# A change to a kernel

A Trainium2 kernel in raw Bass. Each change is traced through the code before it is run; then its result is given, and at the end why.

## The inputs

From the reference program:

~~~python
D_MODEL = 1024
BATCH = 1
SEQ = 1024
DEPTH = 2
DEC_BATCH = 8
DEC_SEQ = 4
PAST_LEN = 8192
PAGE_SIZE = 128
N_MIXERS = 2
BRANCH = D_MODEL
HEAD_DIM = 128
N_HEADS = BRANCH // HEAD_DIM
HEAD_DK = HEAD_DIM
HEAD_DV = HEAD_DIM
CONV_W = 3
HGRN_CHUNK = 64
N_CONV_LAYERS = (DEPTH + 1) // 2
N_HGRN_LAYERS = DEPTH // 2
RMS_EPS = 1e-6
LOG_F_FLOOR = -20.0
kernel_name = "hybrid_shortconv_hgrn2_decode_step"
_drawn_inputs = setup_inputs
def setup_inputs(seed: int = 0) -> dict:
    key = jax.random.key(seed)
    ks = jax.random.split(key, 11)
    E = BRANCH
    return {
        "x_prompt": jax.random.normal(ks[0], (BATCH, SEQ, D_MODEL), jnp.float32),
        "x_sample": jax.random.normal(ks[1], (DEC_BATCH, DEC_SEQ, D_MODEL), jnp.float32),
        "state_conv": jax.random.normal(ks[2], (N_CONV_LAYERS, DEC_BATCH, CONV_W - 1, E), jnp.float32),
        "state_hgrn": 0.5 * jax.random.normal(ks[3], (N_HGRN_LAYERS, DEC_BATCH, N_HEADS, HEAD_DK, HEAD_DV), jnp.float32),
        "norm_pre": 1.0 + 0.05 * jax.random.normal(ks[4], (DEPTH, D_MODEL), jnp.float32),
        "w_in": jax.random.normal(ks[5], (DEPTH, D_MODEL, 4 * E), jnp.float32) * D_MODEL ** -0.5,
        "conv_w": jax.random.normal(ks[6], (N_CONV_LAYERS, CONV_W, E), jnp.float32) * CONV_W ** -0.5,
        "hgrn_lb_logits": 0.5 * jax.random.normal(ks[7], (N_HGRN_LAYERS, E), jnp.float32),
        "hgrn_onorm": 1.0 + 0.05 * jax.random.normal(ks[8], (N_HGRN_LAYERS, HEAD_DV), jnp.float32),
        "w_out": jax.random.normal(ks[9], (DEPTH, E, D_MODEL), jnp.float32) * E ** -0.5,
        "norm_post": 1.0 + 0.05 * jax.random.normal(ks[10], (DEPTH, D_MODEL), jnp.float32),
    }
def setup_inputs(seed=0):
    import zlib
    import numpy as np
    out = dict(_drawn_inputs(seed))
    spreads = {}
    factors = {}
    for name, (base, spread) in spreads.items():
        noise = np.random.default_rng([zlib.crc32(name.encode()), seed]).standard_normal(out[name].shape)
        drawn = base * np.exp(spread * noise) if base else spread * noise
        out[name] = __import__('jax').numpy.asarray(drawn.astype(out[name].dtype))
    for name, factor in factors.items():
        out[name] = (out[name] * factor).astype(out[name].dtype)
    return out
~~~

## The kernel

This version passes the check below. Parts that the changes do not touch are left out, as marked.

~~~python
from contextlib import ExitStack
import concourse.bass as bass
from concourse import mybir
F32 = mybir.dt.float32
F32R = mybir.dt.float32r
U8 = mybir.dt.uint8
ALU = mybir.AluOpType
ACT = mybir.ActivationFunctionType
AX = mybir.AxisListType
P = 128
HP = P // 2
D = 1024
KT = D // P
NP = 1024
NB, NS = 8, 4
NSAMP = NB * NS
T = NP + NSAMP
CH = T // 3
NCH = 3
CK = NP // P
EPS = 1e-6
# ... lines 22 to 27 stand in the diff
HALF = D // 2
HT, QT = T // 2, T // 4
NQ = 4
KH = KT // 2
PRODUCTS = ("m1", "m2", "m6", "m7", "m5", "m4", "m3")
ORDER2 = (4, 0, 5, 1, 6, 2, 8, 3, 7)
PARTS = 4
class Events:
    def __init__(self, sem, names):
        self.sem, self.names = sem, list(names)
        self.index = {n: k for k, n in enumerate(self.names)}
        self.cursor = 0
    def now(self, name):
        assert self.names[self.cursor % len(self.names)] == name, (name, self.names[self.cursor % len(self.names)])
        self.cursor += 1
        return self.sem
    def many(self, *names):
        for n in names:
            self.now(n)
        return self.sem, len(names)
    def at(self, round_, name):
        return round_ * len(self.names) + self.index[name] + 1
def build(nc, x_prompt, x_sample, state_conv, state_hgrn, norm_pre, w_in, conv_w, lb_logits, onorm,
          w_out, norm_post, y_prompt, y_sample, conv_p, conv_s, hgrn_p, hgrn_s):
    ctx = ExitStack()
    with ctx:
        def sb(name, shape, dt=F32):
            return ctx.enter_context(nc.sbuf_tensor(name, shape, dt))
        def sem(name):
            return ctx.enter_context(nc.semaphore(name))
# ... lines 58 to 74 left out
        B_OP = {"m1": operand(reg_a, 0), "m2": operand(reg_a, 1), "m6": operand(reg_a, 2), "m7": operand(reg_a, 3),
# ... lines 76 to 83 left out
        ident = sb("ident", [P, P])
        cst = sb("cst", [P, 65])
        PRE, POST, CW, LBL, ONRM = 0, 2 * KT, 4 * KT, 7 * KT, 8 * KT
        lb = sb("lb", [P, 2, KT])
        eps = sb("eps", [P, 1])
# ... lines 89 to 92 left out
        small = sb("small", [P, 48])
# ... lines 94 to 112 left out
        UL = 2 + NP
# ... lines 114 to 116 left out
        c_gate = pl.take(T)
# ... lines 118 to 137 left out
        r_am = pl.take(CK * P)
        r_kt = pl.take((CK + 1) * P)
        r_K = pl.take(T)
        r_Q, r_f, r_q, r_kr, r_vr, r_g = [pl.take(T) for _ in range(6)]
        r_vt = pl.take((CK + 1) * P)
        r_s = pl.take(CK * P)
        assert pl.at <= ARENA
# ... lines 145 to 153 stand in the diff
        kv_stk = nc.alloc_sbuf_tensor_at("kv_stacked", [P, (CK + 1) * P], F32R, offset=arena_at + 4 * CK * P)
        r_as = sb("r_as", [NSAMP, NSAMP])
# ... lines 156 to 161 stand in the diff
        o_n = [rows_at((3 + i) * D) for i in range(2)]
        o_t = rows_at(5 * D + 224 + T)
        o_g = rows_at(8 * T + 64)
        o_tr = [rows_at(8 * T + 64 + (1 + i) * D) for i in range(2)]
        assert 8 * T + 64 + 3 * D <= ARENA
        y_smp = [rows_at(5 * D), o_tr[0]]
        STAGE_AT = (5 * D + 224 + T + D, 8 * T + 64 + 2 * D)
        stage = [nc.alloc_sbuf_tensor_at(f"sample_stage{i}", [P, 2 * KT * NSAMP], F32R, offset=arena_at + 4 * at)
                 for i, at in enumerate(STAGE_AT)]
        def o_part(i, half):
            rows = (wraw[:, 0].rearrange("p k c -> p (k c)"), wraw[:, 1].rearrange("p k c -> p (k c)"), r_q, r_vr)[i]
            return rows[:, half * HALF:(half + 1) * HALF]
        bank = [ctx.enter_context(nc.psum_tensor(f"bank{i}", [P, 512], F32)) for i in range(8)]
        x1_dram = nc.dram_tensor("x1_scratch", (T, D), F32, kind="Internal").ap()
# ... lines 176 to 181 left out
        pool_ev = Events(sem("pool_ev"), ["id0", "id"] + [f"m{m}{s}" for m in MASKED for s in "abc"]
                         + [f"b{g}{s}" for g in range(3) for s in "abc"]
                         + ["d0", "d1", "d2", "e0", "e1", "e2", "qb0", "as0"])
        S_AN = Events(sem("start_act_norm"), ["sq", "sd"])
        S_AT = Events(sem("start_act_split"), ["hi"])
        S_DN = Events(sem("start_dve_norm"), ["rs", "xn"])
        S_DT = Events(sem("start_dve_split"), ["ta", "tb"])
        S_LO = Events(sem("start_dve_lo"), ["lo"])
        T_DVE = Events(sem("sums_dve"), ["t1", "t3", "t2", "l7", "l6", "l5", "t4", "l4"])
        T_ACT = Events(sem("sums_act"), ["h5", "h7", "h6", "h4"])
        S_PE = Events(sem("start_pe"), ["ta", "tb"])
        eps_set = sem("eps_set")
        K_PE, K_DVE, K_ACT = sem("const_pe"), sem("const_dve"), sem("const_act")
        F_ACT = Events(sem("first_act"), [f"g{q}" for q in range(NQ)])
        F_DVE = Events(sem("first_dve"), ["st", "cw", "a0", "a1", "a2", "last", "o"])
        W_HI = Events(sem("block_hi"), PRODUCTS)
        W_LO = Events(sem("block_lo"), ["s3", "s1", "m1", "m2", "s2", "s4", "m6", "m7", "m5", "m4", "m3"])
        M_PE = Events(sem("block_product"), [f"{m}{q}" for m in PRODUCTS for q in range(2)])
        C_ACT = Events(sem("conv_act"), [f"{s}{side}{q}" for side in "ab" for s in ("m1", "u2", "m7") for q in range(2)]
                       + ["g1", "g0"])
        PAIR = [f"c{x}{{}}{q}" for x in ("11", "22", "21") for q in range(2)]
        C_DVE = Events(sem("conv_dve"), [n.format("a") for n in PAIR] + ["u0", "u10", "u11", "st", "cw", "a0", "a1", "a2", "last"]
                       + [n.format("b") for n in PAIR[0:2]] + ["acc0"] + [n.format("b") for n in PAIR[2:]])
        O_DVE = Events(sem("conv_out_dve"), ["acc10", "acc11", "oz", "o"])
# ... lines 206 to 208 left out
        A_PO = Events(sem("out_act"), ["s0", "s1", "sd1", "sq", "sd2"])
        V_PO = Events(sem("out_dve"), ["t0", "ms", "t1", "rs", "x1", "rs2", "xn"])
        P_TR = Events(sem("turn_pe"), ["ta", "tb"])
        V_TR = Events(sem("turn_dve"), ["ga", "gb", "lo"])
        A_TR = Events(sem("turn_act"), ["hi"])
        A_P2 = Events(sem("out2_act"), ["s0", "s1", "sd1"])
        V_P2 = Events(sem("out2_dve"), ["t0", "ms", "t1", "rs", "x"])
        first_half_x = sem("first_half_x")
        S_ACT = Events(sem("sample_low_act"), ["l0", "l1"])
        S_STG = Events(sem("sample_stage_act"), ["hi", "lo"])
# ... lines 219 to 231 stand in the diff
        s0_in, s0_out, sp_out = sem("s0_in"), sem("s0_out"), sem("sp_out")
        g_in = sem("norm_post_in")
        xr_in = [sem(f"residual_in{i}") for i in range(3)]
        stored = [sem(f"rows_stored{i}") for i in range(3)]
# ... lines 236 to 253 left out
        def rows_of(i):
            return P if i < CK else NSAMP
# ... lines 256 to 258 left out
        def _(sp):
# ... lines 260 to 270 left out
            sp.dma_start(st_vec[ONRM:ONRM + 1, :], onorm).then_inc(vec_in, 16)
            sp.dma_start(st_row[0:2 * NB, :], state_conv[0].rearrange("b w c -> (b w) c")).then_inc(cst_in, 16)
# ... lines 273 to 419 left out
        def _(pe):
# ... lines 421 to 610 left out
            for i in range(3, TT):
                pe.wait_ge(V_PO.sem, V_PO.at(i - 3, "t1"))
                for k in range(KT):
# ... lines 614 to 617 left out
                    elif i == TT - 1 and k < 2:
                        mm.then_inc(w_used, 1)
                    if (i, k) in TURN:
                        turn_rows(TURN[i, k])
            h1, o1 = planes(reg_a), planes(reg_b)
            def tokens(c, n=P):
                return slice(c * P, c * P + n)
            def level(h, m):
# ... lines 626 to 633 stand in the diff
                        at, rows = i * HP, slice(i % 2 * HP, (i % 2 + 1) * HP)
                        rhs = r_Q[:, at:at + HP].rearrange("p (b two r) -> p b two r", two=2, r=m)[:, :, 1, :]
                        mm = nc.tensor.matmul(b[rows, i * HP // 2:(i + 1) * HP // 2].rearrange("p (b r) -> p b r", r=m),
                                              r_K[:, at:at + HP], rhs, start=True, stop=True)
                mm.then_inc(PR.now(f"L{m}"), 1)
            def turn_output(h):
# ... lines 640 to 647 stand in the diff
                        turn_output(last)
                elif s == 1:
                    for c in range(NCH):
                        pe.wait_ge(bank_free[c], emptied(bank_use(NW2) + 2 + 4 * h))
                    if last is not None:
                        pe.wait_ge(o_rdy, last + 1)
                    pe.wait_ge(VR.sem, VR.at(h, "v3"))
                    for c in range(CK):
                        nc.tensor.transpose(bank[5 + c // 4][:, tokens(c % 4)], r_vr[:, tokens(c)], ident[:, :])
                    nc.tensor.transpose(bank[7][0:STK, 128:256], r_vt[:, CK * P:CK * P + STK], ident[:, :]).then_inc(PR.now("vt"), 1)
                elif s == 3:
                    pe.wait_ge(VR.sem, VR.at(h, "vs"))
                    for i in range(2 * CK):
                        at, rows = i * HP, slice(i % 2 * HP, (i % 2 + 1) * HP)
                        nc.tensor.matmul(bank[3 + i // CK][rows, i % CK * HP:(i % CK + 1) * HP], r_K[:, at:at + HP],
                                         r_Q[:, at:at + HP], start=True, stop=True)
                    nc.tensor.matmul(bank[7][0:NSAMP, 0:NSAMP], r_K[:, NP:], r_Q[:, NP:], start=True,
                                     stop=True).then_inc(PR.now("dg"), 1)
                elif s == 5:
                    pe.wait_ge(VR.sem, VR.at(h, "k3c"))
                    nc.tensor.transpose(bank[7][0:STK, 0:P], k_stk[:, 0:STK], ident[:, :]).then_inc(PR.now("kst"), 1)
                    level(h, 8)
                elif s == 6:
                    pe.wait_ge(VR.sem, VR.at(h, "w8"))
                    level(h, 16)
# ... lines 673 to 689 stand in the diff
                elif s == 7:
                    pe.wait_ge(VR.sem, VR.at(h, "w32"))
                    level(h, 64)
                elif s == 8:
                    pe.wait_ge(VR.sem, VR.at(h, "w64"))
                    for c in range(CK):
                        mm = nc.tensor.transpose(bank[5 + c // 4][:, tokens(c % 4)], r_K[:, tokens(c)], ident[:, :])
                    mm.then_inc(PR.now("kt"), 1)
                elif s == 9:
                    pe.wait_ge(AR.sem, AR.at(h, "kt"))
                    for c in range(CK):
                        mm = nc.tensor.matmul(bank[5 + c // 4][:, tokens(c % 4)], r_kt[:, tokens(c)], r_vt[:, tokens(c)],
                                              start=True, stop=True)
                    mm.then_inc(PR.now("u"), 1)
                elif s == 10:
                    pe.wait_ge(VR.sem, VR.at(h, f"s{CK - 1}"))
                    for c in range(CK):
                        dst = bank[3 + c // 4][:, tokens(c % 4)]
                        mm = nc.tensor.matmul(dst, r_am[:, tokens(c)], r_vt[:, tokens(c)], start=True, stop=(c == 0))
                        if c:
                            mm = nc.tensor.matmul(dst, r_Q[:, tokens(c)], r_s[:, tokens(c - 1)], start=False, stop=True)
                        if c % 4 == 3:
                            mm.then_inc(PR.now(f"o{c // 4}"), 1)
# ... lines 713 to 757 left out
            for s in range(12):
                if s < 2:
                    runs[s]()
                if s == 4:
                    pe.wait_ge(AR.sem, AR.at(KT - 1, "vt"))
# ... lines 763 to 800 left out
        def _(act):
            A = nc.scalar.activation
# ... lines 803 to 806 left out
            def normalise(i):
# ... lines 808 to 811 left out
                A(reg_b[0:r, 0:D], st_x[i % 3][0:r, :], ACT.Square,
                  accum_out=small[0:r, i:i + 1]).then_inc(S_AN.now("sq"), 1)
                act.wait_ge(S_AN.sem, S_AN.at(i, "sq"))
                A(small[0:r, 16 + i:17 + i], small[0:r, i:i + 1], ACT.Sqrt, bias=eps[0:r, :],
                  scale=1.0 / D).then_inc(S_AN.now("sd"), 1)
# ... lines 817 to 821 left out
            def token_hi(q):
                act.wait_ge(S_DT.sem, S_DT.at((2, 4, 6, 8)[q], "tb"))
                for kk in range(2):
                    ins = A(B_OP[(("m1", "m4"), ("m2", "m3"))[kk][q // 2]][0][:, :, q % 2 * QT:(q % 2 + 1) * QT],
                            h_raw[:, kk * KH:(kk + 1) * KH, q * QT:(q + 1) * QT], ACT.Copy)
                ins.then_inc(S_AT.now("hi"), 1)
            us = c_u[:, UL:].rearrange("p (b s) -> p b s", b=NB)
            def first_v(q):
# ... lines 830 to 832 left out
                ins = A(c_u[:, 2 + a:2 + e], bank[b][:, 0:e - a], ACT.Copy)
                if q == NQ - 1:
                    ins = A(us[:, :, 2:], bank[b][:, e - a:QT].rearrange("p (b s) -> p b s", b=NB), ACT.Copy)
# ... lines 836 to 980 left out
            def root(n, src, dst, r, scale=1.0 / D):
                return A(small[0:r, col(n, dst):col(n, dst) + 1], small[0:r, col(n, src):col(n, src) + 1], ACT.Sqrt,
                         bias=eps[0:r, :], scale=scale)
            def stage_sample(layer):
                for i, src in enumerate(planes((reg_a, reg_b)[layer])):
                    A(stage[layer][:, :].rearrange("p (k s t) -> p k s t", k=KT, s=2)[:, :, i], src[:, :, NP:],
                      ACT.Copy).then_inc(S_STG.now(("hi", "lo")[i]), 1)
            def sample_low(layer, b):
                for half in range(2):
                    A(y_smp[layer][0:NSAMP, half * HALF:(half + 1) * HALF], bank[b + half][NSAMP:2 * NSAMP, :],
                      ACT.Copy).then_inc(S_ACT.now(f"l{half}"), 1)
# ... lines 992 to 1003 left out
            def turned_hi(i):
                r = rows_of(i)
                act.wait_ge(V_TR.sem, V_TR.at(i, "gb"))
                A(planes(reg_a)[0][:, :, i * P:i * P + r], o_tr[i % 2].rearrange("p (k t) -> p k t", k=KT)[:, :, 0:r],
                  ACT.Copy).then_inc(A_TR.now("hi"), 1)
            def evac(kind, c, done, h):
# ... lines 1010 to 1016 left out
                elif kind == "z":
                    A(r_g[:, cols], src, ACT.Sigmoid).then_inc(z_sig, 1)
                elif kind == "v":
                    A(r_vr[:, cols], src, ACT.Copy).then_inc(bank_free[c], 1)
                else:
                    A(r_f[:, cols], src, ACT.Sigmoid)
                    A(r_kr[:, cols], src, ACT.Sigmoid, scale=-1.0).then_inc(bank_free[c], 1)
# ... lines 1024 to 1027 left out
            for i in range(TT):
                r = rows_of(i)
                act.wait_ge(V_PO.sem, V_PO.at(i, "ms"))
                root(i, "ms", "sd", r).then_inc(A_PO.now("sd1"), 1)
# ... lines 1032 to 1049 left out
            def turn_hi(h):
                act.wait_ge(o_rdy, h + 1)
                A(reg_b[:, bass.ds(h * 2 * T, T)], r_o, ACT.Copy).then_inc(o_hi, 1)
            states = r_s.rearrange("p (b v) -> p b v", b=NB)
            def rec(h, s, last):
                if s == 0:
                    if last is not None:
                        act.wait_ge(ot_done, last + 1)
                    act.wait_ge(VR.sem, VR.at(h, "tt"))
                    gates = r_f.rearrange("p (b n) -> p b n", n=B8)
                    two = r_tt[:, :].rearrange("p (b n) -> p b n", n=B4)
                    for dst, n, src in ((r_gk, 2, gates[:, :, 3]), (r_gk, 1, two[:, :, 1]),
                                        (r_gq, 4, gates[:, :, 4]), (r_gq, 5, two[:, :, 2])):
                        ins = A(dst.rearrange("p (b n) -> p b n", n=B8)[:, :, n], src, ACT.Copy)
                    ins.then_inc(AR.now("gc"), 1)
                elif s == 1:
# ... lines 1066 to 1070 left out
                    act.wait_ge(PR.sem, PR.at(h, "vt"))
                    A(v_stk[0:STK, :], bank[7][0:STK, P:2 * P], ACT.Copy).then_inc(AR.now("vh"), 1)
                    for half in range(2):
                        ins = A(r_vt[:, half * 512:(half + 1) * 512], bank[5 + half][:, :], ACT.Copy)
                    ins.then_inc(AR.now("vt"), 1)
                    if last is not None:
                        turn_hi(last)
                elif s == 5:
                    act.wait_ge(PR.sem, PR.at(h, "kst"))
                    act.wait_ge(pool_rec, h + 1)
# ... lines 1081 to 1090 stand in the diff
                elif s == 8:
                    act.wait_ge(PR.sem, PR.at(h, "kt"))
                    for half in range(2):
                        ins = A(r_kt[:, half * 512:(half + 1) * 512], bank[5 + half][:, :], ACT.Copy)
                    ins.then_inc(AR.now("kt"), 1)
                elif s == 10:
                    act.wait_ge(PR.sem, PR.at(h, "o1"))
# ... lines 1098 to 1106 stand in the diff
            for n, (i, c) in enumerate(FIRST):
                if n == 6:
                    for k in range(3):
                        act.wait_ge(stored[k], 48)
                    act.wait_ge(V_TR.sem, V_TR.at(TT - 1, "lo"))
# ... lines 1112 to 1127 left out
            def move_parts(first, last):
                for n in range(first, last):
                    act.wait_ge(part_done, n + 1)
                    A(o_part(n // 2, n % 2), bank[n % 3][:, :], ACT.Copy).then_inc(part_moved, 1)
# ... lines 1132 to 1136 left out
            A(r_f, r_f, ACT.Identity, bias=lbh[:, 0:1], scale=lbh[:, 1:2]).then_inc(E_ACT.now("fa"), 1)
            A(r_K, r_kr, ACT.Identity, scale=lbh[:, 1:2]).then_inc(E_ACT.now("k"), 1)
            A(r_Q, r_q, ACT.Copy).then_inc(E_ACT.now("qc"), 1)
            split_hi(0, NW3 // 2 + 1, G_OUT2 - 3)
            for s in range(12):
                rec(KT - 1, s, KT - 2)
                if s == 1:
                    for c in range(NCH):
                        act.wait_ge(proj_done, G_OUT2 - 3 + c + 1)
                        A(r_g[:, c * CH:(c + 1) * CH], bank[c][:, 0:CH], ACT.Silu).then_inc(bank_free[c], 1)
# ... lines 1147 to 1176 left out
            for n in range(TT):
# ... lines 1178 to 1182 left out
                root(n, "ms", "sd", r).then_inc(A_P2.now("sd1"), 1)
        @block.vector
        def _(dve):
# ... lines 1186 to 1190 left out
            V.memset(eps[:, :], EPS).then_inc(eps_set, 1)
            dve.wait_ge(K_PE, 1)
            V.tensor_copy(cst[:, :], bank[7][:, 0:65]).then_inc(K_DVE, 1)
# ... lines 1194 to 1196 left out
            V.tensor_tensor(st_lb[:, 0], cst[:, LBL:LBL + KT], cst[:, LBL:LBL + KT], ALU.subtract).then_inc(K_DVE, 1)
            def normalise(i):
                r = P if i < 8 else NSAMP
                dve.wait_ge(S_AN.sem, S_AN.at(i, "sd"))
                V.reciprocal(small[0:r, 32 + i:33 + i], small[0:r, 16 + i:17 + i]).then_inc(S_DN.now("rs"), 1)
                dve.wait_ge(S_DN.sem, S_DN.at(i, "rs"))
# ... lines 1203 to 1206 left out
            def token_lo(q):
                dve.wait_ge(S_AT.sem, S_AT.at(q, "hi"))
                cols = slice(q % 2 * QT, (q % 2 + 1) * QT)
                for kk in range(2):
                    op = B_OP[(("m1", "m4"), ("m2", "m3"))[kk][q // 2]]
                    ins = V.tensor_tensor(op[1][:, :, cols], h_raw[:, kk * KH:(kk + 1) * KH, q * QT:(q + 1) * QT],
                                          op[0][:, :, cols].bitcast(F32), ALU.subtract)
                ins.then_inc(S_LO.now("lo"), 1)
            us = c_u[:, UL:].rearrange("p (b s) -> p b s", b=NB)
            accs = c_acc[:, NP:].rearrange("p (b s) -> p b s", b=NB)
            def first_u(q):
# ... lines 1218 to 1221 left out
                ins = V.tensor_tensor(c_u[:, 2 + a:2 + e], c_u[:, 2 + a:2 + e], bank[b][:, 0:e - a], ALU.mult)
                if q == NQ - 1:
                    ins = V.tensor_tensor(us[:, :, 2:], us[:, :, 2:], bank[b][:, e - a:QT].rearrange("p (b s) -> p b s", b=NB),
# ... lines 1225 to 1262 left out
            def taps(j, ev, round_):
                V.tensor_copy(us[:, :, 0:2], c_st[:, bass.ds(j * 2 * NB, 2 * NB)]
                              .rearrange("p (b w) -> p b w", b=NB)).then_inc(ev.now("st"), 1)
                for w in range(3):
                    ins = V.tensor_copy(c_w[:, w:w + 1], cst[:, bass.ds(j + CW + w * KT, 1)])
# ... lines 1268 to 1285 left out
            def block_sums(p, *names):
                for name in names:
                    if name == "s3":
                        dve.wait_ge(w_in_s[0], 16 * p + 48)
                        dve.wait_ge(w_in_s[1], 16 * p + 48)
                        ins = V.tensor_tensor(S3, A11, A21, ALU.subtract)
                    elif name == "s1":
                        dve.wait_ge(W_LO.sem, W_LO.at(p, "s3"))
                        ins = V.tensor_tensor(A21, A21, A22, ALU.add)
                    elif name == "s2":
                        dve.wait_ge(W_LO.sem, W_LO.at(p, "m2"))
                        ins = V.tensor_tensor(A11, A21, A11, ALU.subtract)
                    else:
                        dve.wait_ge(W_LO.sem, W_LO.at(p, "s2"))
                        ins = V.tensor_tensor(A12, A12, A11, ALU.subtract)
# ... lines 1301 to 1372 left out
            def conv_pair(j, side, first=False, last=False):
# ... lines 1374 to 1384 left out
                else:
                    for q in range(2):
# ... lines 1387 to 1389 left out
                        ins = V.tensor_tensor(c_u[:, 2 + a:2 + e], bk[:, 0:e - a], c_gate[:, a:e], ALU.mult)
                        if q:
                            ins = V.tensor_tensor(us[:, :, 2:], bk[:, e - a:QT].rearrange("p (b s) -> p b s", b=NB),
# ... lines 1393 to 1440 left out
            def sample_sum(layer, b):
                for half in range(2):
                    own = y_smp[layer][0:NSAMP, half * HALF:(half + 1) * HALF]
                    dve.wait_ge(S_ACT.sem, S_ACT.at(layer, f"l{half}"))
                    V.tensor_tensor(own, own, bank[b + half][0:NSAMP, :], ALU.add).then_inc(S_SUM.now(f"y{half}"), 1)
                return [y_smp[layer][:, half * HALF:(half + 1) * HALF] for half in range(2)]
            def scaled_y(n, r, V_ev, A_ev, sources, x_ready, split=False):
# ... lines 1448 to 1455 left out
                V.reciprocal(col(n, "rs", r), col(n, "sd", r)).then_inc(V_ev.now("rs"), 1)
                dve.wait_ge(V_ev.sem, V_ev.at(n, "rs"))
                dve.wait_ge(xr_in[n % 3], x_ready)
                if split:
                    V.scalar_tensor_tensor(o_x[n % 3][0:r, 0:HALF], o_t[0:r, 0:HALF], col(n, "rs", r), o_x[n % 3][0:r, 0:HALF],
                                           ALU.mult, ALU.add).then_inc(first_half_x, 1)
                part = slice(HALF if split else 0, D)
                return V.scalar_tensor_tensor(o_x[n % 3][0:r, part], o_t[0:r, part], col(n, "rs", r), o_x[n % 3][0:r, part],
                                              ALU.mult, ALU.add)
            def turned(i):
                r = rows_of(i)
                dst = o_tr[i % 2].rearrange("p (k t) -> p k t", k=KT)
# ... lines 1468 to 1470 left out
                for half, (name, g_name) in enumerate((("ta", "ga"), ("tb", "gb"))):
                    dve.wait_ge(P_TR.sem, P_TR.at(i, name))
                    src = bank[6 + half][:, :].rearrange("p (k t) -> p k t", k=4)[:, :, 0:r]
                    first = PRE + KT + 4 * half
                    g = cst[:, first:first + 4].unsqueeze(2).broadcast_to([P, 4, r])
                    V.tensor_tensor(dst[:, 4 * half:4 * half + 4, 0:r], src, g, ALU.mult).then_inc(V_TR.now(g_name), 1)
# ... lines 1477 to 1485 left out
            for i in range(TT):
# ... lines 1487 to 1499 left out
                V.reciprocal(col(i, "rs2", r), col(i, "sd2", r)).then_inc(V_PO.now("rs2"), 1)
# ... lines 1501 to 1509 left out
            def pairs(ap, m):
                v = ap.rearrange("p (b two r) -> p b two r", two=2, r=m)
                return v[:, :, 0, :], v[:, :, 1, :]
            def level(h, m):
                dve.wait_ge(VR.sem, VR.at(h, f"u{m // 2}"))
                dve.wait_ge(PR.sem, PR.at(h, f"L{m}"))
                nb = NP // (2 * m)
                kl, _ = pairs(r_K[:, 0:NP], m)
                _, qr = pairs(r_Q[:, 0:NP], m)
                tt = r_tt[:, 0:NP // 2].rearrange("p (b two r) -> p b two r", two=2, r=m // 2)[:, :, :, 0]
                tl, tr = tt[:, :, 0], tt[:, :, 1]
# ... lines 1521 to 1527 stand in the diff
                        ins = V.tensor_copy(dst, b[0:m, :].rearrange("p (c t) -> p c t", c=CK)[:, :, i * m:(i + 1) * m])
                else:
                    dst = r_am.rearrange("p (c b two r) -> p c b two r", c=CK, two=2, r=m)[:, :, :, 1, :]
                    shape = [P, CK, 64 // m, m]
                    mask = masks[m][:, :].rearrange("p (b r) -> p b r", r=m)
                    ins = V.copy_predicated(dst, mask.unsqueeze(1).broadcast_to(shape),
                                            b[:, :].rearrange("p (c b r) -> p c b r", c=CK, r=m))
                ins.then_inc(VR.now(f"c{m}"), 1)
# ... lines 1536 to 1539 left out
            def prepare(h, final=False):
# ... lines 1541 to 1543 left out
                V.tensor_copy(r_vt[:, CK * P:CK * P + STK].rearrange("p (g t) -> p g t", g=3),
                              r_vr[:, NP:].unsqueeze(1).broadcast_to([P, 3, NSAMP])).then_inc(VR.now("v3"), 1)
                if final:
                    dve.wait_ge(E_ACT.sem, E_ACT.at(0, "fa"))
                else:
                    V.tensor_copy(r_Q, r_q).then_inc(VR.now("qc"), 1)
                    dve.wait_ge(VR.sem, VR.at(h, "lb"))
                    V.tensor_scalar(r_K, r_kr, lbh[:, 1:2], None, ALU.mult).then_inc(VR.now("k"), 1)
                    V.tensor_scalar(r_f, r_f, lbh[:, 1:2], lbh[:, 0:1], ALU.mult, ALU.add).then_inc(VR.now("fa"), 1)
                    dve.wait_ge(VR.sem, VR.at(h, "fa"))
                V.tensor_scalar(r_f, r_f, F_FLOOR, None, ALU.max).then_inc(*VR.many(*(("qc", "k", "fa", "f") if final else ("f",))))
                dve.wait_ge(VR.sem, VR.at(h, "f"))
# ... lines 1556 to 1564 stand in the diff
                                ALU.subtract).then_inc(o_lo, 1)
            def rec(h, s, last, final=False):
                f1, f2, f5, f6, f7 = [every(r_f, B8, i) for i in (1, 2, 5, 6, 7)]
                t1, t2, t3 = [every(r_tt[:, :], B4, i) for i in (1, 2, 3)]
                gk, gq = [[every(g, B8, i) for i in range(B8)] for g in (r_gk, r_gq)]
                if s == 0:
# ... lines 1571 to 1579 left out
                    V.reciprocal(gk[7], gq[7])
                    V.reciprocal(gq[0], gk[0]).then_inc(VR.now("ri"), 1)
# ... lines 1582 to 1589 left out
                elif s == 1:
                    dve.wait_ge(VR.sem, VR.at(h, "i1"))
                    dve.wait_ge(AR.sem, AR.at(h, "gc"))
                    dve.wait_ge(pool_one, h + 1)
                    V.tensor_tensor(r_kq, r_kq, arena[:, 0:2 * T], ALU.mult).then_inc(VR.now("kq"), 1)
                    dve.wait_ge(PR.sem, PR.at(h, "vt"))
                    dve.wait_ge(AR.sem, AR.at(h, "vh"))
                    third = slice(2 * NSAMP, 3 * NSAMP)
                    V.tensor_tensor(v_stk[third, :], bank[7][third, P:2 * P], v_stk[third, :].bitcast(F32),
                                    ALU.subtract).then_inc(VR.now("vl"), 1)
                    V.tensor_copy(r_vt[0:NSAMP, CK * P:], bank[7][0:NSAMP, P:2 * P]).then_inc(VR.now("vs"), 1)
                    if last is not None and not final:
                        turn_lo(last)
                elif s == 3:
                    dve.wait_ge(PR.sem, PR.at(h, "dg"))
# ... lines 1605 to 1607 left out
                    for half in range(2):
                        ins = V.copy_predicated(r_am[:, half * 512:(half + 1) * 512].rearrange("p (c t) -> p c t", c=4),
                                                mask8[:, :].unsqueeze(1).broadcast_to([P, 4, P]),
                                                bank[3 + half][:, :].rearrange("p (c t) -> p c t", c=4))
                    ins.then_inc(VR.now("am"), 1)
                    V.copy_predicated(r_as[:, :], mask4[:, :], bank[7][0:NSAMP, 0:NSAMP]).then_inc(VR.now("as"), 1)
                    dve.wait_ge(VR.sem, VR.at(h, "u2"))
                    quads = every(r_tt[:, :], 2, 0)
                    for i, ap in enumerate((r_Q, r_K)):
                        whole = ap[:, 0:NP].rearrange("p (b n) -> p b n", n=B8)
                        V.tensor_tensor(whole, whole, every(quads[:, 0:NP // B4], 2, i).unsqueeze(2)
                                        .broadcast_to([P, NP // B8, B8]), ALU.mult)
                        own = ap[:, NP:].rearrange("p (b two n) -> p b two n", two=2, n=B4)[:, :, i]
                        ins = V.tensor_tensor(own, own, every(quads[:, NP // B4:], 2, i).unsqueeze(2)
                                              .broadcast_to([P, NB // 2, B4]), ALU.mult)
                    ins.then_inc(VR.now("w4"), 1)
# ... lines 1624 to 1630 stand in the diff
                                  r_K[:, NP:].unsqueeze(1).broadcast_to([P, 3, NSAMP])).then_inc(VR.now("k3c"), 1)
                elif 5 <= s <= 6:
                    if s == 5:
                        dve.wait_ge(AR.sem, AR.at(h, "kts"))
                        second = slice(NSAMP, 2 * NSAMP)
# ... lines 1636 to 1638 left out
                elif s == 7:
                    level(h, 32)
                    dve.wait_ge(PR.sem, PR.at(h, "us"))
                    dve.wait_ge(VR.sem, VR.at(h, "u2"))
                    st = r_s.rearrange("p (b v) -> p b v", b=NB)
                    tot = r_tt[:, NP // 2:].rearrange("p (b two) -> p b two", two=2)[:, :, 0]
                    V.tensor_tensor(st, st, tot.unsqueeze(2).broadcast_to([P, NB, P]), ALU.mult).then_inc(VR.now("ss"), 1)
                    dve.wait_ge(VR.sem, VR.at(h, "ss"))
                    for half, name in enumerate(("sn0", "snew")):
                        V.tensor_tensor(r_s[:, half * 512:(half + 1) * 512], r_s[:, half * 512:(half + 1) * 512],
                                        bank[5 + half][:, :], ALU.add).then_inc(VR.now(name), 1)
                    level(h, 64)
                elif s == 9:
                    dve.wait_ge(PR.sem, PR.at(h, "u"))
                    dve.wait_ge(s0_out, h * 16 + 16)
                    for c in range(CK):
                        cols = slice(c * P, (c + 1) * P)
                        src = bank[5 + c // 4][:, (c % 4) * P:(c % 4 + 1) * P]
                        if c == 0:
                            ins = V.tensor_copy(r_s[:, cols], src)
                        else:
                            dve.wait_ge(VR.sem, VR.at(h, f"s{c - 1}"))
                            ins = V.scalar_tensor_tensor(r_s[:, cols], r_s[:, (c - 1) * P:c * P], r_tt[:, c * 64:c * 64 + 1],
                                                         src, ALU.mult, ALU.add)
                        ins.then_inc(VR.now(f"s{c}"), 1)
                elif s == 10:
                    for half in range(2):
                        dve.wait_ge(AR.sem, AR.at(h, f"sq{half}"))
# ... lines 1667 to 1682 stand in the diff
                cols = slice(c * CH, (c + 1) * CH)
                dve.wait_ge(sig, 3 * j + (c + 1))
                V.scalar_tensor_tensor(buf[:, cols], buf[:, cols], QSCALE if kind == "q" else 1.0, bank[c][:, 0:CH],
                                       ALU.mult, ALU.mult).then_inc(bank_free[c], 1)
            evac("q", 0, 0)
# ... lines 1688 to 1693 left out
            def iteration(j, last):
                prepare(j - 1)
                for t, kind in enumerate("qzvf"):
                    for c in range(NCH):
                        if kind == "q":
                            evac("q", c, j)
                        elif kind == "z":
# ... lines 1701 to 1753 left out
~~~

## The check

Each version is built for the chip and then run in the instruction-level simulator with its race detector on. The run must end, and the outputs must be finite and agree with the reference within bounds. A version can fail by a data race, a semaphore race, a deadlock, NaN or inf, wrong values, a read of memory that it has not written, or a refusal by the build. The simulator fills memory that was never written with NaN and refuses most reads of bytes that still belong to an earlier tile. The race detector takes semaphore waits and drains, with what follows from them, as order. Queue order serves between TensorE's matmuls and transposes, except in the row-tile case below; on another engine it does not order a compute instruction's write after an earlier compute instruction's read, whatever the distance. It also counts as data races, when nothing orders them, two engines on one PSUM bank and 32-partition quadrant, reads included; two matmuls from different row tiles of one tiling mode into one bank and quadrant; and two Pool instructions in which different Q7 cores both read or both write the same 16 partitions, the cores being counted from each operand's start partition. A wait on an engine's compute instruction covers its earlier compute instructions. Most reads of SBUF or PSUM bytes last written under another tensor's name are refused, padding included.

## Change 1, to the kernel above

~~~diff
--- before.py
+++ after.py
@@ -22,6 +22,8 @@
 F_FLOOR = 2.061153622438558e-09
 QSCALE = float(P) ** -0.5
 B4, B8 = 4, 8
+NG = 4
+GR = NSAMP // NG
 LEVELS = (8, 16, 32, 64)
 MASKED = (8, 16)
 TT = CK + 1
@@ -145,9 +147,9 @@
         r_gk, r_gq = arena[:, 0:T], arena[:, T:2 * T]
         r_kq = arena[:, (2 * CK + 1) * P:(2 * CK + 1) * P + 2 * T]
         r_tt = sb("r_tt", [P, T // 2])
-        r_qb = sb("r_qb", [P, NB * (NSAMP + NS)])
         os_at = nc.sbuf_base
         r_os = sb("r_os", [P, P])
+        r_qb = sb("r_qb", [P, (2 * NB + 1) * NS])
         STK = 3 * NSAMP
         k_stk = r_os
         v_stk = nc.alloc_sbuf_tensor_at("v_stacked", [P, P], F32R, offset=os_at)
@@ -156,6 +158,8 @@
         lbh = sb("lbh", [P, 2])
         r_o = r_kr
         r_sq = r_Q
+        def group_rows(g):
+            return slice(g * NSAMP, g * NSAMP + GR)
         def rows_at(at):
             return arena[:, at:at + D]
         o_x = [rows_at(i * D) for i in range(3)]
@@ -219,13 +223,13 @@
         S_SUM = Events(sem("sample_sum_dve"), ["y0", "y1"])
         V_Y = Events(sem("out2_sum"), ["y0", "y1"])
         q_sig, z_sig = sem("q_sig"), sem("z_sig")
-        PR = Events(sem("rec_pe"), ["vt", "dg", "kst", "L8", "L16", "os", "us", "L32", "L64",
+        PR = Events(sem("rec_pe"), ["vt", "dg", "kst", "L8", "L16", "us", "os", "L32", "L64",
                                     "kt", "u", "o0", "o1"])
         VR = Events(sem("rec_dve"), ["lb", "v3", "qc", "k", "fa", "f", "tt", "g4", "g3", "ri", "i3", "i2", "i1", "kq",
                                      "vl", "vs", "u2", "am", "as", "w4", "u4", "qb", "k3c", "kl", "w8", "c8", "u8", "w16", "c16", "u16", "w32", "c32", "u32", "ss",
                                      "sn0", "snew", "w64", "c64", "u64"]
-                    + [f"s{c}" for c in range(CK)] + ["r0", "r1", "rs", "rss", "on0", "on1", "ons"])
-        AR = Events(sem("rec_act"), ["gc", "vh", "vt", "kts", "os", "sqs", "kt", "sq0", "sq1", "sd", "sds"])
+                    + [f"s{c}" for c in range(CK)] + ["r0", "r1", "rs", "on0", "on1", "ons"])
+        AR = Events(sem("rec_act"), ["gc", "vh", "vt", "kts", "os", "sqs", "kt", "sq0", "sq1", "sd"])
         pool_rec, pool_one, am_zero = sem("rec_pool"), sem("gate_ones"), sem("am_zero")
         E_ACT = Events(sem("last_head_act"), ["fa", "k", "qc"])
         ot_done, o_rdy, o_hi, o_lo = sem("ot_done"), sem("o_rdy"), sem("o_hi"), sem("o_lo")
@@ -626,8 +630,8 @@
                 b = bank[3 + LEVELS.index(m) % 2]
                 if m >= 32:
                     for i in range(NP // (2 * m)):
-                        at = 2 * i * m
-                        mm = nc.tensor.matmul(b[0:m, i * m:(i + 1) * m], r_K[:, at:at + m], r_Q[:, at + m:at + 2 * m],
+                        at, first = 2 * i * m, (i % 2 * m if m == HP else 0)
+                        mm = nc.tensor.matmul(b[first:first + m, i * m:(i + 1) * m], r_K[:, at:at + m], r_Q[:, at + m:at + 2 * m],
                                               start=True, stop=True)
                 else:
                     for i in range(2 * CK):
@@ -640,8 +644,7 @@
                 pe.wait_ge(VR.sem, VR.at(h, "ons"))
                 for c in range(CK):
                     nc.tensor.transpose(bank[5 + c // 4][:, tokens(c % 4)], r_kt[:, tokens(c)], ident[:, :])
-                nc.tensor.transpose(bank[7][:, 256:256 + NSAMP], r_kt[0:NSAMP, CK * P:],
-                                    ident[0:NSAMP, 0:NSAMP]).then_inc(ot_done, 1)
+                nc.tensor.transpose(bank[7][:, 256:256 + P], r_kt[:, CK * P:], ident[:, :]).then_inc(ot_done, 1)
             def rec(h, s, last):
                 if s == 0:
                     if last is not None:
@@ -673,17 +676,21 @@
                     pe.wait_ge(AR.sem, AR.at(h, "kts"))
                     pe.wait_ge(VR.sem, VR.at(h, "kl"))
                     pe.wait_ge(s0_in, h * 16 + 16)
-                    for b in range(NB):
-                        nc.tensor.matmul(bank[7][0:NSAMP, 0:P], r_qb[:, b * NSAMP:(b + 1) * NSAMP], r_s[:, tokens(b)],
-                                         start=(b == 0), stop=False)
-                    mm = nc.tensor.matmul(bank[7][0:NSAMP, 0:P], r_as[0:NSAMP, :], r_vt[0:NSAMP, CK * P:],
-                                          start=False, stop=True)
-                    mm.then_inc(PR.now("os"), 1)
                     pe.wait_ge(AR.sem, AR.at(h, "vt"))
                     for half in range(2):
                         mm = nc.tensor.matmul(bank[5 + half][:, :], kv_stk[0:STK, CK * P:],
                                               kv_stk[0:STK, half * 512:(half + 1) * 512], start=True, stop=True)
                     mm.then_inc(PR.now("us"), 1)
+                    for g in range(NG):
+                        nc.tensor.matmul(bank[7][group_rows(g), 0:P], r_as[0:NSAMP, g * GR:(g + 1) * GR],
+                                         r_vt[0:NSAMP, CK * P:], start=True, stop=False)
+                    for odd in range(2):
+                        for g in range(NG):
+                            b = 2 * g + odd
+                            at = b * GR + (0 if odd else NS)
+                            mm = nc.tensor.matmul(bank[7][group_rows(g), 0:P], r_qb[:, at:at + GR], r_s[:, tokens(b)],
+                                                  start=False, stop=bool(odd))
+                    mm.then_inc(PR.now("os"), 1)
                 elif s == MID:
                     pe.wait_ge(VR.sem, VR.at(h, "w16"))
                     level(h, 32)
@@ -1081,10 +1088,10 @@
                     A(kv_stk[0:STK, CK * P:], bank[7][0:STK, 0:P], ACT.Copy).then_inc(AR.now("kts"), 1)
                 elif s == 6:
                     act.wait_ge(PR.sem, PR.at(h, "os"))
-                    A(r_os[0:NSAMP, :], bank[7][0:NSAMP, 0:P], ACT.Copy).then_inc(AR.now("os"), 1)
+                    A(r_os[:, :], bank[7][:, 0:P], ACT.Copy).then_inc(AR.now("os"), 1)
                     act.wait_ge(AR.sem, AR.at(h, "os"))
-                    A(bank[7][0:NSAMP, P:2 * P], r_os[0:NSAMP, :], ACT.Square,
-                      accum_out=small[0:NSAMP, CK:CK + 1]).then_inc(AR.now("sqs"), 1)
+                    A(bank[7][:, P:2 * P], r_os[:, :], ACT.Square,
+                      accum_out=small[:, CK:CK + 1]).then_inc(AR.now("sqs"), 1)
                 elif s == 7:
                     act.wait_ge(VR.sem, VR.at(h, "snew"))
                     act.dma_start(hgrn_s[0, :, bass.ds(h, 1)].rearrange("b h k v -> k (b h) v"), states).then_inc(s0_out, 16)
@@ -1098,9 +1105,7 @@
                     for half in range(2):
                         A(r_sq[:, half * 512:(half + 1) * 512], bank[3 + half][:, :], ACT.Square).then_inc(AR.now(f"sq{half}"), 1)
                     act.wait_ge(VR.sem, VR.at(h, "r1"))
-                    A(small[:, 16:16 + CK], small[:, 0:CK], ACT.Sqrt, bias=eps[:, :], scale=1.0 / P).then_inc(AR.now("sd"), 1)
-                    A(small[0:NSAMP, 16 + CK:17 + CK], small[0:NSAMP, CK:CK + 1], ACT.Sqrt, bias=eps[0:NSAMP, :],
-                      scale=1.0 / P).then_inc(AR.now("sds"), 1)
+                    A(small[:, 16:17 + CK], small[:, 0:CK + 1], ACT.Sqrt, bias=eps[:, :], scale=1.0 / P).then_inc(AR.now("sd"), 1)
                     act.wait_ge(VR.sem, VR.at(h, f"s{CK - 1}"))
                     act.dma_start(hgrn_p[0, 0, bass.ds(h, 1)].rearrange("h k v -> k (h v)"),
                                   r_s[:, (CK - 1) * P:]).then_inc(sp_out, 16)
@@ -1521,7 +1526,12 @@
                 V.tensor_tensor(qr, qr, tl.unsqueeze(2).broadcast_to([P, nb, m]), ALU.mult)
                 V.tensor_tensor(kl, kl, tr.unsqueeze(2).broadcast_to([P, nb, m]), ALU.mult).then_inc(VR.now(f"w{m}"), 1)
                 b = bank[3 + LEVELS.index(m) % 2]
-                if m >= 32:
+                if m == HP:
+                    dst = r_am[0:m, :].rearrange("p (c two t) -> p c two t", two=2, t=P)[:, :, :, m:]
+                    for odd in range(2):
+                        src = b[odd * m:(odd + 1) * m, :].rearrange("p (c two t) -> p c two t", two=2, t=m)
+                        ins = V.tensor_copy(dst[:, :, odd], src[:, :, odd])
+                elif m >= 32:
                     for i in range(64 // m):
                         rows, cols = slice(2 * i * m, (2 * i + 1) * m), slice((2 * i + 1) * m, (2 * i + 2) * m)
                         dst = r_am[rows, :].rearrange("p (c t) -> p c t", c=CK)[:, :, cols]
@@ -1556,9 +1566,11 @@
                 V.tensor_tensor(r_tt[:, :], every(r_f, 2, 0), every(r_f, 2, 1), ALU.mult).then_inc(VR.now("tt"), 1)
             def gate(h):
                 dve.wait_ge(ot_done, h + 1)
-                for a, b, src in ((0, 512, bank[5][:, :]), (512, NP, bank[6][:, :]), (NP, T, bank[7][:, 256:256 + NSAMP])):
-                    ins = V.scalar_tensor_tensor(r_o[:, a:b], src, cst[:, ONRM:ONRM + 1], r_g[:, a:b], ALU.mult, ALU.mult)
-                ins.then_inc(o_rdy, 1)
+                for a, b, src in ((0, 512, bank[5][:, :]), (512, NP, bank[6][:, :])):
+                    V.scalar_tensor_tensor(r_o[:, a:b], src, cst[:, ONRM:ONRM + 1], r_g[:, a:b], ALU.mult, ALU.mult)
+                grouped = bank[7][:, 256:256 + P].rearrange("p (g n) -> p g n", g=NG)[:, :, 0:GR]
+                V.scalar_tensor_tensor(r_o[:, NP:].rearrange("p (g n) -> p g n", g=NG), grouped, cst[:, ONRM:ONRM + 1],
+                                       r_g[:, NP:].rearrange("p (g n) -> p g n", g=NG), ALU.mult, ALU.mult).then_inc(o_rdy, 1)
             def turn_lo(h):
                 dve.wait_ge(o_hi, h + 1)
                 V.tensor_tensor(reg_b[:, bass.ds(h * 2 * T + T, T)], r_o, reg_b[:, bass.ds(h * 2 * T, T)].bitcast(F32),
@@ -1624,7 +1636,7 @@
                     dve.wait_ge(VR.sem, VR.at(h, "w4"))
                     tl, tr = [every(r_tt[:, 0:NP // 2], B4, 2 * i) for i in range(2)]
                     V.tensor_tensor(tl, tl, tr, ALU.mult).then_inc(VR.now("u4"), 1)
-                    V.tensor_copy(r_qb[:, :].rearrange("p (b s) -> p b s", b=NB)[:, :, 0:NS],
+                    V.tensor_copy(r_qb[:, NS:].rearrange("p (b two s) -> p b two s", two=2, s=NS)[:, :, 0],
                                   r_Q[:, NP:].rearrange("p (b s) -> p b s", b=NB)).then_inc(VR.now("qb"), 1)
                     dve.wait_ge(pool_rec, h + 1)
                     V.tensor_copy(k_stk[:, 0:STK].rearrange("p (g t) -> p g t", g=3),
@@ -1667,16 +1679,14 @@
                         V.tensor_reduce(small[:, 4 * half:4 * half + 4], r_sq[:, half * 512:(half + 1) * 512]
                                         .rearrange("p (c v) -> p c v", c=4), AX.X, ALU.add).then_inc(VR.now(f"r{half}"), 1)
                     dve.wait_ge(AR.sem, AR.at(h, "sd"))
-                    V.reciprocal(small[:, 32:32 + CK], small[:, 16:16 + CK]).then_inc(VR.now("rs"), 1)
-                    dve.wait_ge(AR.sem, AR.at(h, "sds"))
-                    V.reciprocal(small[0:NSAMP, 32 + CK:33 + CK], small[0:NSAMP, 16 + CK:17 + CK]).then_inc(VR.now("rss"), 1)
-                    dve.wait_ge(VR.sem, VR.at(h, "rss"))
+                    V.reciprocal(small[:, 32:33 + CK], small[:, 16:17 + CK]).then_inc(VR.now("rs"), 1)
+                    dve.wait_ge(VR.sem, VR.at(h, "rs"))
                     for half in range(2):
                         V.tensor_tensor(r_kt[:, half * 512:(half + 1) * 512].rearrange("p (c v) -> p c v", c=4),
                                         bank[3 + half][:, :].rearrange("p (c v) -> p c v", c=4),
                                         small[:, 32 + 4 * half:36 + 4 * half].unsqueeze(2).broadcast_to([P, 4, P]),
                                         ALU.mult).then_inc(VR.now(f"on{half}"), 1)
-                    V.tensor_scalar(r_kt[0:NSAMP, CK * P:], r_os[0:NSAMP, :], small[0:NSAMP, 32 + CK:33 + CK], None,
+                    V.tensor_scalar(r_kt[:, CK * P:], r_os[:, :], small[:, 32 + CK:33 + CK], None,
                                     ALU.mult).then_inc(VR.now("ons"), 1)
             def evac(kind, c, j):
                 sig, buf = (q_sig, r_q) if kind == "q" else (z_sig, r_g)
~~~

### Trace

1. The hunks in order.
 - NG=4 and GR=8 are added.
 - `r_qb` shrinks from 288 to 68 columns and moves after `r_os`.
 - `group_rows(g)` gives rows 32g..32g+7.
 - In PR, "us" and "os" swap. "rss" and "sds" go.
 - PE level 64 alternates bank 4 rows 0:64 and 64:128.
 - `turn_output` transposes all 128 rows of the sample block into bank 7 columns 256:384.
 - At PE s==6, "us" goes first, then four groups of sample products in bank 7.
 - ACT s==6 works on 128 rows. The two Sqrts become one.
 - DVE: the level 64 copy becomes two instructions, `gate` reads grouped columns, the "qb" layout changes, one reciprocal remains, and "ons" covers 128 rows.

2. Allocation. `os_at = nc.sbuf_base` still directly precedes `r_os`, and `v_stk` takes that offset. `r_tt` is 528*4 = 2112 bytes, a multiple of 32. `r_qb` at 272 bytes now follows, so its size cannot shift the `v_stk` alias. SBUF use falls.

3. Layout of `r_qb`. The copy writes the view of `r_qb[:, NS:]`, so q_b sits at 4+8b..8b+7, with zeros at 0..3 and 8b+8..8b+11. For b=0, at=4: q_0, then zeros 8..11. For b=1, at=8: zeros 8..11, then q_1 at 12..15. For b=6, at=52: q_6, then zeros 56..59. For b=7, at=56: zeros 56..59, then q_7 at 60..63. Even b fills output rows 0..3 and odd b rows 4..7 of the group, so token 8g+4*odd+s = 4b+s lands at row 32g+4*odd+s. The zeroing under "qb0" is in left-out lines, and the diff does not alter it.

4. Does the accumulation survive four `start=True` matmuls in one bank? The Trainium skill's PSUM page says the clear covers the bank times the quadrants written. Each group lies in its own quadrant. Group g does start=True with `r_as[0:32, 8g:8g+8]`, then b=2g and b=2g+1 with start=False. Nothing clears that quadrant between them. The row tiles all start at row 0, as K=32 or K=128. Output starts of 0, 32, 64 and 96 are positions that the TensorE page lists. The groups hold.

5. Inputs of those matmuls. PE waits "kts" and "kl". VR order puts "vs", "as" and "qb" before "kl", and `s0_in` covers `r_s`. "kst" data in bank 7 columns 0:P has been read by ACT ("kts") and DVE ("kl"), so it may be overwritten. The "us" matmuls write banks 5 and 6 after the AR "vt" wait, and ACT's `pool_rec` wait precedes "kts", which covers the stacked V.

6. Question: with "us" before "os", can DVE overwrite `r_s` while PE still reads it? At s==7 DVE multiplies `st` in place after waiting for "us", which no longer covers "os". Its first call there is `level(h, 32)`, which waits `PR.at(h, "L32")`. PR is now ..., L16 (5), us (6), os (7), L32 (8). Reaching 8 in the round includes os at 7, and PE issues in that order. The in-place write is behind all reads of `r_s`.

7. Event order. PE at s==6 calls `level(h, 16)`, then us, then os, matching PR. ACT emits sq0, sq1, sd; DVE emits r0, r1, rs, on0, on1, ons. The asserts in `now` agree on the printed lines. Left-out lines that name "rss" or "sds" cannot be seen.

8. ACT at s==6 reads `bank[7][:, 0:P]`, though only 32 rows are fresh. Are the others written and finite? Rows 0..95 hold the "kst" transpose, 96 rows by 128 columns. Rows 104..127 were last filled by earlier uses. `turned` reads all of `bank[7][:, :]` for 128-row tiles after "tb", so PE had written all 128 partitions and 512 columns there. These are finite activations, under the same tensor name. Their squares plus eps give finite roots and reciprocals. They never feed back into bank 7 columns 0:P.

9. Names and widths. ACT writes `r_os[:, :]` and reads it back under that name after the "os" wait. Earlier readers of those bytes include Pool on `v_stk` (before `pool_rec`) and PE's `k_stk` transpose (before PR "os"). DVE writes `r_kt[:, CK*P:]` on all 128 rows and PE reads it after "ons". Its earlier readers under `kv_stk` include the "us" matmuls, which DVE waited for. Next head's `v_stk` write comes after ACT's wait on VR "tt", past "ons".

10. Bank 7 collisions. ACT now touches four quadrants. PE's next bank 7 write is `turn_output`, behind "ons", which follows "sd" and thus the Square. DVE's bank 7 reads "vl", "vs" and "as" precede "kl"; its later level copies use banks 3 and 4. `gate(last)` precedes the vt transpose through `o_rdy`. No pair remains open.

11. Merged Sqrt. It reads `small[:, 0:9]`. Column 8 comes from ACT's own "sqs", and columns 0..7 from DVE r0 and r1. ACT waits for "r1", and DVE had waited for "sq1", a count beyond "sqs", so the accumulator is complete. The reciprocal waits "sd", and its readers wait "rs". Next head's write of column 8 comes after VR "tt", hence after "rs" of this head, hence after "sd".

12. Level 64. For i=0, at=0, the output is rows 0:64, columns 0:64. For i=3, at=384, it is rows 64:128, columns 192:256. For i=7, it is rows 64:128, columns 448:512. DVE with odd=1 takes rows 64:128 and `src[:, :, 1]`, columns 128c+64.., which is i=2c+1. The destination is chunk 2c+1, rows 0:64, columns 64:128. Shapes are [64, 4, 64] on both sides. Moving start partition 64 to 0 resembles the m=32 copy, which moves rows 0:32 to rows 64:96. The new rows of bank 4 were last read by "c16", and PE waits "w32", which follows it.

13. Turned samples. Column 256+32g+n of bank 7 is row 32g+n. `grouped` is [128, 4, 8] and matches `r_o[:, NP:]` and `r_g[:, NP:]` in the same view. Token 8g+n agrees with step 3. There is one PSUM input, with fp32 output in SBUF.

14. `turn_output` reads full rows of columns that `r_gq` overlaps (2048..2111). ACT waits `ot_done` before the next gates, and `gate` on DVE does too; the 128-row chunks of `r_kt` already needed that order.

15. Forecast: no fault is found. The riskiest new access is DVE's in-place scaling of `r_s` beside the moved "os" reads; the "L32" wait inside `level(h, 32)` closes it. Stale rows in bank 7 rank second, closed by the full-bank transposes of step 8. What remains is the left-out zeroing and builder limits on narrow column tiles.

Verdict before the run: it passes the check (chance of passing: 87 in 100).

### Result

The version passed the check. It also gave the right result on a Trainium2 chip.

## Why change 1 passed

A near version failed with a data race:

~~~text
PsumBankConflict: PSUM bank conflict (core 0): PE WRITE(bank7) and the earlier PE WRITE(bank7) both use PSUM bank 7, partitions 0-31, and nothing orders them: the earlier instruction is PE instruction #4006 and engine PE is only synchronized with PE instructions through #3949. PSUM collision: two Tensor Engine matmuls from different row tiles (stationary operands at SBUF partitions 0 and 32, tiling mode 32x128) write the same PSUM bank quadrant (partitions 0-127 and 0-127) without ordering. The PE array runs different row tiles of one tiling mode concurrently; on trn2 this is NRT error 1004 (PSUM_COLLISION) at 4 or more fp32 columns per matmul and silently wrong sums at 1-2 columns.
[cut]
~~~

From that version to this one:

~~~diff
--- before.py
+++ after.py
@@ -645,8 +645,5 @@
                 for c in range(CK):
                     nc.tensor.transpose(bank[5 + c // 4][:, tokens(c % 4)], r_kt[:, tokens(c)], ident[:, :])
-                for g in range(NG):
-                    rows = group_rows(g)
-                    mm = nc.tensor.transpose(bank[7][:, 256 + g * GR:256 + (g + 1) * GR], r_kt[rows, CK * P:], ident[rows, rows])
-                mm.then_inc(ot_done, 1)
+                nc.tensor.transpose(bank[7][:, 256:256 + P], r_kt[:, CK * P:], ident[:, :]).then_inc(ot_done, 1)
             def rec(h, s, last):
                 if s == 0:
@@ -1570,7 +1567,9 @@
             def gate(h):
                 dve.wait_ge(ot_done, h + 1)
-                for a, b, src in ((0, 512, bank[5][:, :]), (512, NP, bank[6][:, :]), (NP, T, bank[7][:, 256:256 + NSAMP])):
-                    ins = V.scalar_tensor_tensor(r_o[:, a:b], src, cst[:, ONRM:ONRM + 1], r_g[:, a:b], ALU.mult, ALU.mult)
-                ins.then_inc(o_rdy, 1)
+                for a, b, src in ((0, 512, bank[5][:, :]), (512, NP, bank[6][:, :])):
+                    V.scalar_tensor_tensor(r_o[:, a:b], src, cst[:, ONRM:ONRM + 1], r_g[:, a:b], ALU.mult, ALU.mult)
+                grouped = bank[7][:, 256:256 + P].rearrange("p (g n) -> p g n", g=NG)[:, :, 0:GR]
+                V.scalar_tensor_tensor(r_o[:, NP:].rearrange("p (g n) -> p g n", g=NG), grouped, cst[:, ONRM:ONRM + 1],
+                                       r_g[:, NP:].rearrange("p (g n) -> p g n", g=NG), ALU.mult, ALU.mult).then_inc(o_rdy, 1)
             def turn_lo(h):
                 dve.wait_ge(o_hi, h + 1)
~~~

The sample rows of each head now sit in four groups, at partitions 0, 32, 64 and 96. The easiest place to break was turning them in `turn_output`. What keeps it right is one transpose over all 128 rows: `nc.tensor.transpose(bank[7][:, 256:256 + P], r_kt[:, CK * P:], ident[:, :])`. `gate` then picks the 8 valid columns of each 32 through `grouped`.

The near version ran four transposes from `r_kt[rows, CK * P:]`, 8 rows each. Their outputs spanned all 128 partitions of bank 7 in adjacent 8-column pieces. The message names two PE writes with stationary operands at SBUF partitions 0 and 32, tiling mode 32x128, in bank 7, with nothing ordering them. Disjoint columns do not help.

The deciding rule stands in the message and on the Trainium skill's PSUM page: two TensorE writes from different row tiles of one tiling mode into one bank and quadrant collide, and queue order does not serve. The kernel before the change made a single transpose from `r_kt[0:NSAMP, CK * P:]`, so it had one row tile.

The sample products in bank 7 are safe differently: every operand starts at partition 0, and each group writes its own quadrant.

The trace in hindsight. Step 4 applied the row-tile rule to the sample products ("The row tiles all start at row 0") but never to `turn_output`, where the near version broke. Steps 8, 13 and 14 covered that transpose only for finite rows, column mapping and reuse of `r_kt`, and step 10 ordered it only against the other engines. Step 6 recounts correctly: "us" 6, "os" 7, "L32" 8, so `level(h, 32)` does guard `r_s`.

Step 3 rested on left-out zeroing, step 5 on the left-out "kl" lines, and step 9 guessed the Pool reader of `v_stk`. The pass settles the trace's doubts about the zero columns, the stale rows and the removed event names; the chip run gave the right result too.

To carry over. When results are spread over partition groups at 0, 32, 64 and 96, check every later matmul or transpose that takes them as stationary operand: separate slices become different row tiles, which in one tiling mode must not write one PSUM bank and quadrant unordered, even in disjoint columns.
